# A change to a kernel

A Trainium2 kernel in raw Bass. Each change is traced through the code before it is run; then its result is given, and at the end why.

## The inputs

From the reference program:

~~~python
D_MODEL = 1024
BATCH = 1
SEQ = 1024
DEPTH = 2
GRID_W = 64
CTX_LEN = 256
D_MIX = D_MODEL
CONV_WIDTH = D_MIX // 4
CONV_KERNEL = 31
ATTN_WIDTH = D_MIX // 2
ATTN_HEAD_DIM = 64
ATTN_HEADS = ATTN_WIDTH // ATTN_HEAD_DIM
ATTN_KV_HEADS = 2
ATTN_GROUP = ATTN_HEADS // ATTN_KV_HEADS
ATTN_WINDOW = 128
ATTN_BLOCK = 128
ROPE_THETA = 10000.0
GLA_WIDTH = D_MIX - CONV_WIDTH - ATTN_WIDTH
GLA_HEADS = 4
GLA_DV = GLA_WIDTH // GLA_HEADS
GLA_DK = GLA_DV // 2
GLA_LOW_RANK = 16
GLA_TAU = 16.0
GLA_CHUNK = 64
NORM_EPS = 1e-6
NEG_INF = -1e30
F32 = jnp.float32
IN_COLUMNS = (
    ('a_val', CONV_WIDTH), ('a_glu', CONV_WIDTH), ('a_gate', CONV_WIDTH),
    ('b_q', ATTN_WIDTH), ('b_k', ATTN_KV_HEADS * ATTN_HEAD_DIM), ('b_v', ATTN_KV_HEADS * ATTN_HEAD_DIM), ('b_gate', ATTN_WIDTH),
    ('c_q', GLA_HEADS * GLA_DK), ('c_k', GLA_HEADS * GLA_DK), ('c_v', GLA_WIDTH),
    ('c_lr_f', GLA_LOW_RANK), ('c_lr_b', GLA_LOW_RANK), ('c_gate', GLA_WIDTH),
)
CHUNK = 64
def setup_inputs(seed=0):
    out = dict(first_inputs(seed))
    for name, value in second_inputs(seed + 1).items():
        if name != "x":
            out[name + "_2"] = value
    return out
def setup_inputs(seed=0):
    import zlib
    import numpy as np
    out = dict(_drawn_inputs(seed))
    spreads = {}
    factors = {'norm1_g_2': 4.268,
     'a_vnorm_g_2': 24.273,
     'a_bs_2': 7.157,
     'b_scale_2': 5.646,
     'c_norm_g_2': 8.0,
     'norm2_g_2': 5.067,
     'conv_b_2': 8.0}
    for name, (base, spread) in spreads.items():
        noise = np.random.default_rng([zlib.crc32(name.encode()), seed]).standard_normal(out[name].shape)
        drawn = base * np.exp(spread * noise) if base else spread * noise
        out[name] = jnp.asarray(drawn.astype(out[name].dtype))
    for name, factor in factors.items():
        out[name] = (out[name] * factor).astype(out[name].dtype)
    return out
~~~

## The kernel

This version passes the check below. Parts that the changes do not touch are left out, as marked.

~~~python
import numpy as np
import concourse.bass as bass
from concourse import mybir
from concourse.alu_op_type import AluOpType as ALU
F32 = mybir.dt.float32
F32R = mybir.dt.float32r
ACT = mybir.ActivationFunctionType
AX = mybir.AxisListType.X
P = 128
D = 1024
DT = D // P
S, C = 1024, 256
# ... lines 13 to 19 left out
HD = 64
# ... lines 21 to 26 left out
IN2 = ["sv0", "sv1", "su0", "su1", "x0", "x1"] + [f"{a}{j}" for j in range(4) for a in "qkvg"]
# ... lines 28 to 56 left out
SEQ = stream()
INDEX = {e[:3]: g for g, e in enumerate(SEQ)}
FIRST_CHUNK = np.cumsum([0] + [len(e[4]) for e in SEQ]).tolist()
def masks():
# ... lines 61 to 95 left out
    at, cols = {}, 0
    for n, a in parts:
        at[n] = (cols, a.shape[1])
        cols += a.shape[1]
    return at, np.concatenate([np.asarray(a, np.float32) for _, a in parts], 1)
# ... lines 101 to 115 left out
def two_mixers(nc, xT, cT, w_mod, w_in1, w_out1, w_up, vec1, vec2, vec3, sinks, gla_up,
               w_in2, w_out2, w_ffn, w_down, a_ws, a_bs, b_w, const, rope1, rope2, out, upto=None, dump=None):
    place = {}
    at = [16512]
# ... lines 120 to 149 left out
    at[0] = body
    h2_hi_ = put("h2_hi", DT * S, F32R)
    h2_lo_ = put("h2_lo", DT * S, F32R)
    h2_hi = h2_hi_[:, :].rearrange("p (j t) -> p j t", t=S)
    h2_lo = h2_lo_[:, :].rearrange("p (j t) -> p j t", t=S)
    work2 = at[0]
    n2 = (229368 - work2) // 4
# ... lines 157 to 159 left out
    wk2 = put("wk2", n2, where=work2)
    gw = put("gw", 2 * DT * T, where=body)
    class Area:
        def __init__(self, tensor, start, end):
            self.t, self.at, self.end = tensor, start, end
        def take(self, n):
            self.at += n
            assert self.at <= self.end, (self.at, self.end)
            return self.t[:, self.at - n:self.at]
    def k(name):
        c, n = CONST_AT[name]
        if name in ("dec", "qdec", "kdec"):
            c -= NC1
            return cst2[:, c:c + n]
        if c > NC1:
            c -= 2048
        return cst[:, c:c + n]
    a = Area(wk1, 0, n1)
    n_t, n_h, n_sq = [a.take(T) for _ in range(2)], [a.take(T) for _ in range(2)], [a.take(T) for _ in range(2)]
# ... lines 179 to 182 left out
    cv_u = [a.take(S + C + 4 * PAD) for _ in range(2)]
    cv_a = [a.take(T) for _ in range(2)]
    a = Area(wk1, 0, n1)
    at_kz = [a.take(T) for _ in range(2)]
# ... lines 187 to 190 left out
    at_s = [a.take(640) for _ in range(2)] + [x[:, 6, 0:640], x[:, 7, 0:640]]
    at_pt = [a.take(640) for _ in range(2)]
# ... lines 193 to 195 left out
    gl_g = [a.take(T) for _ in range(2)]
# ... lines 197 to 206 left out
    gl_x1 = [a.take(512) for _ in range(2)]
    gl_x2 = [a.take(256) for _ in range(2)]
    gl_kz = [a.take(1024) for _ in range(2)]
    gl_a = [a.take(512) for _ in range(2)]
    gl_tmp = a.take(512)
    gl_vz = [a.take(512) for _ in range(2)]
    gl_uz = a.take(512)
    gl_s = [a.take(256) for _ in range(6)]
    gl_dec = a.take(4 * NTT)
    gl_sq, gl_rs = gl_la, gl_e
    a = Area(wk2, 0, n2)
    m_t, m_h, m_sq = [a.take(S) for _ in range(2)], [a.take(S) for _ in range(2)], [a.take(S) for _ in range(2)]
    m_rs = a.take(S)
    xold2 = m_t
    a = Area(wk2, 0, n2)
    sg_v = [a.take(S) for _ in range(2)]
    sg_vz_ = a.take(NBLK * 512)
    sg_vz = sg_vz_.rearrange("p (t h e) -> p t h e", h=4, e=P)
# ... lines 225 to 240 stand in the diff
    a = Area(wk2, 2 * g_n * S, n2)
    ff_up = [a.take(S + 2) for _ in range(4)]
    ff_c = [a.take(S) for _ in range(2)]
    psum = [nc.alloc_psum_tensor(f"bank{i}", [P, 512], F32) for i in range(8)]
    scratch = [nc.dram_tensor(f"residual{i}", [P, DT, S], F32, kind="Internal").ap() for i in range(3)]
    names = """raw_in0 raw_in1 params_in x_in cond_in wm_in0 wm_in1 wm_in2 wm_in3 wm_in4 wm_in5 rope_in up_in
        w_split acc_ready acc_free0 acc_free1 acc_free2
# ... lines 248 to 257 left out
        m_tables sg_ready sg_turned sg_col_ready sg_vz_ready sg_sum sg_mixed po_in po_ready po_sum po_mixed
        re_clear re_cs_in re_raw_ready re_rot re_cos re_roped re_vt re_vt_turned re_v_in re_kt re_kd_ready re_kz_ready
# ... lines 260 to 262 left out
    sem = {n: nc.alloc_semaphore(n) for n in names}
# ... lines 264 to 283 left out
    def proj_index(l, name):
        return INDEX[("in1", l, IN1.index(name))]
    def psum_of(q):
        return psum[q % 3]
    with block:
        @block.sync
        def _(sp):
            def load_weights(g):
                kind, l, i, nk, _ = SEQ[g]
                if g >= 2:
                    sp.wait_ge(sem["w_split"], g - 1)
                src = {"in1": w_in1, "out1": w_out1, "in2": w_in2, "out2": w_out2, "up": w_ffn}.get(kind)
                if kind == "down":
                    grp, d = i
                    f0, f1 = GROUPS[grp]
                    src = w_down[l, d, :, f0 * P:f1 * P]
                else:
                    src = src[l, i]
# ... lines 302 to 307 left out
            def load_old(n, src, width, dst):
                if n >= 2:
                    sp.wait_ge(sem["res_ready"], n - 1)
                sp.dma_start(dst[n % 2][:, 0:width], src).then_inc(sem[f"xold_in{n % 2}"], 16)
# ... lines 312 to 322 left out
            for l in layers:
                for i, name in enumerate(IN1):
# ... lines 325 to 338 left out
                for d in range(DT):
                    load_weights(INDEX[("out1", l, d)])
# ... lines 341 to 351 left out
            if not upto or upto[0] == "two":
                sp.wait_ge(sem["fin_ready"], 8)
                sp.dma_start(scratch[1], x2).then_inc(sem["store1"], 16)
                sp.dma_start(cst2, const[:, NC1:NC1 + 2048]).then_inc(sem["m_tables"], 16)
                for l in layers:
                    for i, name in enumerate(IN2):
                        if name == "sv0":
                            sp.wait_ge(sem["h_ready"], 8 * (3 + 2 * l))
                            sp.dma_start(sg_ws, a_ws[l]).then_inc(sem["m_tables"], 16)
                            sp.dma_start(sg_bs, a_bs[l]).then_inc(sem["m_tables"], 16)
                            sp.dma_start(po_w, b_w[l]).then_inc(sem["m_tables"], 16)
                        if name == "q0":
                            sp.wait_ge(sem["po_mixed"], 2 * (l + 1))
                            sp.wait_ge(sem["sg_mixed"], 2 * (l + 1))
                            sp.dma_start(re_cs, rope2).then_inc(sem["re_cs_in"], 16)
                        load_weights(INDEX[("in2", l, i)])
                    if upto and upto[1] == l:
                        break
                    sp.wait_ge(sem["lo_ready"], 16 + 8 * (l + 1))
                    if l == 0:
# ... lines 372 to 374 left out
                    for d in range(DT):
                        load_weights(INDEX[("out2", l, d)])
# ... lines 377 to 379 left out
                    for f in range(NF):
                        load_weights(INDEX[("up", l, 2 * f)])
                        load_weights(INDEX[("up", l, 2 * f + 1)])
                        for d in range(DT if f in AFTER else 0):
                            load_weights(INDEX[("down", l, (AFTER[f], d))])
# ... lines 385 to 404 left out
        def _(pe):
            mm = nc.tensor.matmul
            ident = k("ident")
            def project_as_ready(g, hi, lo, ready, before):
                _, _, _, nk, chunks = SEQ[g]
                pe.wait_ge(sem["w_split"], g + 1)
                wh, wl = w_hi[:, (g % 2) * 1024:], w_lo[:, (g % 2) * 1024:]
                for ci in range(len(chunks)):
                    q = FIRST_CHUNK[g] + ci
                    if q >= 3:
                        pe.wait_ge(sem[f"acc_free{q % 3}"], q // 3)
                for kt in range(nk):
                    ws = slice(kt * P, (kt + 1) * P)
                    pe.wait_ge(sem[ready], before + kt + 1)
                    for ci, (t0, n) in enumerate(chunks):
                        o = psum_of(FIRST_CHUNK[g] + ci)[:, 0:n]
                        mm(o, wh[:, ws], hi[:, kt, t0:t0 + n], start=kt == 0, stop=False)
                        mm(o, wh[:, ws], lo[:, kt, t0:t0 + n], start=False, stop=False)
                        last = mm(o, wl[:, ws], hi[:, kt, t0:t0 + n], start=False, stop=kt == nk - 1)
                        if kt == nk - 1:
                            last.then_inc(sem["acc_ready"], 1)
            def project(g, hi, lo, f0=None, only=None):
                _, _, _, nk, chunks = SEQ[g]
                pe.wait_ge(sem["w_split"], g + 1)
                wh, wl = w_hi[:, (g % 2) * 1024:], w_lo[:, (g % 2) * 1024:]
                for ci, (t0, n) in enumerate(chunks):
                    if only is not None and ci != only:
                        continue
                    q = FIRST_CHUNK[g] + ci
                    if q >= 3:
                        pe.wait_ge(sem[f"acc_free{q % 3}"], q // 3)
                    o = psum_of(q)[:, 0:n]
                    for kt in range(nk):
                        ws = slice(kt * P, (kt + 1) * P)
                        at_ = kt if f0 is None else (f0 + kt) % NG
                        mm(o, wh[:, ws], hi[:, at_, t0:t0 + n], start=kt == 0, stop=False)
                        mm(o, wh[:, ws], lo[:, at_, t0:t0 + n], start=False, stop=False)
                        last = mm(o, wl[:, ws], hi[:, at_, t0:t0 + n], start=False, stop=kt == nk - 1)
                    last.then_inc(sem["acc_ready"], 1)
# ... lines 444 to 460 left out
            for l in layers:
# ... lines 462 to 499 left out
                def scores(i):
                    j, n, g = ATT[l][i]
                    lo, hi, _ = near(n)
# ... lines 503 to 510 left out
                def turn(i):
                    j, n, g = ATT[l][i]
                    lo, hi, _ = near(n)
# ... lines 514 to 518 left out
                def weigh(i):
                    j, n, g = ATT[l][i]
                    lo, hi, _ = near(n)
# ... lines 522 to 533 left out
                for j in range(4):
# ... lines 535 to 543 left out
                    for q in range(FIRST_CHUNK[proj_index(l, f"bg{j}") + 1] - 3, FIRST_CHUNK[proj_index(l, f"bg{j}") + 1]):
                        pe.wait_ge(sem[f"acc_free{q % 3}"], q // 3 + 1)
# ... lines 546 to 578 left out
                def sums(n):
# ... lines 580 to 586 left out
                    mm(psum[5][:, 3 * P:4 * P], k("aftb"), la[:, P:2 * P], start=True, stop=True).then_inc(sem["cum_ready"], 1)
# ... lines 588 to 623 left out
                sums(1)
                within(0)
                for n in range(NTT):
                    if n + 2 < NTT:
                        sums(n + 2)
# ... lines 629 to 631 left out
                def update_back(n):
# ... lines 633 to 635 left out
                    for c in range(2):
                        last = mm(psum[3 + n % 2][:, c * 256:(c + 1) * 256], gl_kdz[:, t, c, 1, :], gl_v[:, t, :], start=True, stop=True)
# ... lines 638 to 641 left out
                for n, t in enumerate(BORD):
                    gt = NTT * l + n
                    pe.wait_ge(sem["sb_ready"], gt + 1)
                    if outs or t < NBLK:
                        if n >= 2:
                            pe.wait_ge(sem["obb_added"], outputs(l, n) - 2)
                        for c in (1, 0):
                            for j in range(2):
                                last = mm(psum[5 + n % 2][:, j * P + c * 64:j * P + (c + 1) * 64],
# ... lines 651 to 657 left out
                for j in range(2):
                    for ci, (t0, w) in enumerate(chunks):
                        b, o = [(3, 0), (4, 0), (5, 0)][ci] if j == 0 else [(6, 0), (7, 0), (5, 256)][ci]
                        last = mm(psum[b][:, o:o + w], k("ones64"), gl_sq[:, j * T + t0:j * T + t0 + w], start=True, stop=True)
# ... lines 662 to 664 left out
                project_as_ready(INDEX[("out1", l, 0)], h_hi, h_lo, "lo_ready", 8 * l)
                for d in range(1, DT):
                    project(INDEX[("out1", l, d)], h_hi, h_lo)
# ... lines 668 to 672 left out
            for l in layers:
                nh = 8 * (3 + 2 * l)
                project_as_ready(INDEX[("in2", l, 0)], h2_hi, h2_lo, "h_ready", nh - 8)
                for i in range(1, 6):
                    project(INDEX[("in2", l, i)], h2_hi, h2_lo)
                pe.wait_ge(sem["sg_ready"], 2 * l + 2)
                for t in range(NBLK):
                    for j in range(2):
# ... lines 681 to 686 stand in the diff
                        for h in (2 * j, 2 * j + 1):
# ... lines 688 to 693 stand in the diff
                        pe.wait_ge(sem["sg_mixed"], 2 * (l + 1))
# ... lines 695 to 701 stand in the diff
                    if name[1] != "4":
                        project(INDEX[("in2", l, IN2.index(name))], h2_hi, h2_lo, only=ci)
                def rotate2(r, m):
                    pe.wait_ge(sem["re_raw_ready"], 2 * r + m + 1)
                    for ci in range(2):
                        last = mm(psum[3 + 2 * m + ci][:, :], k("rot"), re_raw[m][:, ci * 512:(ci + 1) * 512], start=True, stop=True)
                    last.then_inc(sem["re_rot"], 1)
                def turn2(b0, src, signal):
                    for t in range(NBLK):
                        last = nc.tensor.transpose(psum[b0 + t // 4][:, (t % 4) * P:(t % 4 + 1) * P], src[:, t * P:(t + 1) * P], ident)
                    last.then_inc(sem[signal], 1)
                def scores2(m):
                    for g in range(2):
                        for n in range(4):
                            sl = slice((4 * (m % 2) + n) * P, (4 * (m % 2) + n + 1) * P)
                            last = mm(psum[3 + g][:, n * P:(n + 1) * P], re_kz[g][:, sl], re_q[:, sl], start=True, stop=True)
                    last.then_inc(sem["re_scores"], 1)
                def output2(m):
# ... lines 720 to 723 left out
                    for n in range(4):
                        b = 4 * (m % 2) + n
                        o = psum[7][:, n * P:(n + 1) * P]
                        mm(o, re_vz[:, b, 0, :], re_a[:, n * P:(n + 1) * P], start=True, stop=False)
                        last = mm(o, re_vz[:, b, 1, :], re_a[:, 512 + n * P:512 + (n + 1) * P], start=False, stop=b == 0)
                        if b:
                            last = mm(o, re_u[:, (b - 1) * P:b * P], re_qd[:, b * P:(b + 1) * P], start=False, stop=True)
                    last.then_inc(sem["re_ysum"], 1)
                def mean2(m):
                    pe.wait_ge(sem["re_ycopied"], m + 1)
                    if m % 2:
                        pe.wait_ge(sem["re_cent"], m)
                    mm(psum[5][:, :], k("ones64"), re_y[:, (m % 2) * 512:(m % 2 + 1) * 512], start=True, stop=True).then_inc(sem["re_mean"], 1)
                def variance2(m):
                    pe.wait_ge(sem["re_sq_ready"], m + 1)
# ... lines 739 to 746 stand in the diff
                        pe.wait_ge(sem["re_am"], 2 * r)
                    rotate2(r, 0)
                    if r:
                        pe.wait_ge(sem["re_cent"], 2 * r)
# ... lines 751 to 757 left out
                    turn2(3, re_raw[0], "re_vt_turned")
# ... lines 759 to 763 left out
                    for t in range(NBLK):
                        last = mm(psum[5 + t // 4][:, (t % 4) * P:(t % 4 + 1) * P], re_kd[:, t * P:(t + 1) * P],
# ... lines 766 to 782 left out
                project_as_ready(INDEX[("out2", l, 0)], h2_hi, h2_lo, "lo_ready", 16 + 8 * l)
                for d in range(1, DT):
                    project(INDEX[("out2", l, d)], h2_hi, h2_lo)
                    add_square(4 + 2 * l, d - 1, CH_LAT, m_sq)
                add_square(4 + 2 * l, DT - 1, CH_LAT, m_sq)
                for f in range(NF):
                    if f == 0:
                        project_as_ready(INDEX[("up", l, 0)], h2_hi, h2_lo, "h_ready", nh)
                    else:
                        project(INDEX[("up", l, 2 * f)], h2_hi, h2_lo)
                    project(INDEX[("up", l, 2 * f + 1)], h2_hi, h2_lo)
                    if f in AFTER:
# ... lines 795 to 797 left out
                        for d in range(DT):
                            project(INDEX[("down", l, (g, d))], g_hi, g_lo, f0)
# ... lines 800 to 803 left out
        def _(act):
            A = nc.scalar.activation
            steps = [0]
            def link(ins):
                steps[0] += 1
                ins.then_inc(sem["act_step"], 1)
                act.wait_ge(sem["act_step"], steps[0])
            def square(n, j, src, sq):
                if j >= 2 or n:
                    act.wait_ge(sem["sq_used"], 8 * n + j - 1 if j >= 2 else 8 * n)
                A(sq[j % 2][:, 0:src.shape[-1]], src, ACT.Square).then_inc(sem["sq_ready"], 1)
# ... lines 815 to 832 left out
            for l in layers:
# ... lines 834 to 839 left out
                def evacuate(g, out_of, func, scale=1.0):
                    for ci, (t0, w) in enumerate(SEQ[g][4]):
                        q = FIRST_CHUNK[g] + ci
                        act.wait_ge(sem["acc_ready"], q + 1)
                        link(A(out_of(t0, w), psum_of(q)[:, 0:w], func, scale=scale))
                        act.sem_inc(sem[f"acc_free{q % 3}"], 1)
                act.wait_ge(sem["h_ready"], 8 * (l + 1))
                for j in range(2):
# ... lines 848 to 850 left out
                    for ci, (t0, w) in enumerate(SEQ[g][4]):
                        q = FIRST_CHUNK[g] + ci
                        act.wait_ge(sem["acc_ready"], q + 1)
                        link(A(cv_sig[:, t0:t0 + w], psum_of(q)[:, 0:w], ACT.Sigmoid))
                        act.sem_inc(sem[f"acc_free{q % 3}"], 1)
                        act.sem_inc(sem["glu_ready"], 1)
                for j in range(2):
                    g = proj_index(l, f"gate{j}")
                    for ci, (t0, w) in enumerate(SEQ[g][4]):
                        q = FIRST_CHUNK[g] + ci
                        act.wait_ge(sem["acc_ready"], q + 1)
                        link(A(x[:, j, t0:t0 + w], psum_of(q)[:, 0:w], ACT.Silu))
                        act.sem_inc(sem[f"acc_free{q % 3}"], 1)
# ... lines 864 to 886 left out
                for b, (t0, t1) in enumerate([(0, 4), (4, 8), (8, 10)]):
                    src = psum[3 + b][:, 0:(t1 - t0) * P].rearrange("p (t e) -> p t e", e=P)
# ... lines 889 to 892 left out
                def copy_context(i):
# ... lines 894 to 897 left out
                    A(at_s[i % 4][:, 0:C], psum[3][:, 0:C], ACT.Copy).then_inc(sem["sca_copied"], 1)
                def exponentials(i):
                    j, n, g = ATT[l][i]
                    s = ATT0[l] + i
                    lo, hi, _ = near(n)
# ... lines 903 to 910 left out
                def copy_turned(i):
                    s = ATT0[l] + i
                    j, n, g = ATT[l][i]
                    lo, hi, _ = near(n)
# ... lines 915 to 959 left out
                for t in range(NTT):
                    act.wait_ge(sem["turned"], NTT * l + t + 1)
                    A(gl_v[:, t, :], psum[3 + t % 5][:, 0:256], ACT.Copy).then_inc(sem["v_copied"], 1)
# ... lines 963 to 978 left out
                for n, t in enumerate(GORD):
                    if n + 2 < NTT:
                        decays(n + 2)
                    if outs or t < NBLK:
                        act.wait_ge(sem["ob_ready"], outputs(l, n))
                        A(x[:, 6:8, t * P:(t + 1) * P], psum[1][:, 0:256].rearrange("p (j t) -> p j t", t=P), ACT.Copy)\
# ... lines 985 to 991 left out
                for j in range(2):
                    for ci, (t0, w) in enumerate(chunks):
# ... lines 994 to 1001 left out
                for j in range(DT):
                    if j >= 6:
                        act.wait_ge(sem["gmix_ready"], 2 * l + j - 5)
                    A(h_hi[:, j, 0:end], x[:, j, 0:end], ACT.Copy).then_inc(sem["hi_ready"], 1)
# ... lines 1006 to 1010 left out
            def evacuate2(g, dst, func, scale=1.0):
                for ci, (t0, w) in enumerate(SEQ[g][4]):
                    q = FIRST_CHUNK[g] + ci
                    act.wait_ge(sem["acc_ready"], q + 1)
                    link(A(dst[:, t0:t0 + w], psum_of(q)[:, 0:w], func, scale=scale))
                    act.sem_inc(sem[f"acc_free{q % 3}"], 1)
            def final(n):
                for j in range(DT):
                    act.wait_ge(sem["t_ready"], 8 * n + j + 1)
                    link(A(x2[:, j], m_t[j % 2], ACT.Copy))
# ... lines 1021 to 1025 left out
            for l in layers:
                w2 = lambda name, i: v2[:, l * NV2 + V2[name] + i:l * NV2 + V2[name] + i + 1]
                norm(3 + 2 * l, m_rs, CH_LAT)
                rounded(3 + 2 * l, 2 + 2 * l, m_t, h2_hi, [(0, S, 0)], lambda j, r: 0.0)
                act.wait_ge(sem["h_ready"], 8 * (3 + 2 * l))
                for j in range(2):
                    evacuate2(INDEX[("in2", l, j)], sg_v[j], ACT.Gelu_apprx_tanh)
                    act.sem_inc(sem["sg_ready"], 1)
                for j in range(2):
                    evacuate2(INDEX[("in2", l, 2 + j)], x2[:, j], ACT.Gelu_apprx_tanh)
# ... lines 1036 to 1045 stand in the diff
                        last = A(x2[:, 2 + j, ci * 512:(ci + 1) * 512], psum[3 + ci][:, :], ACT.Copy, scale=w2("bs", j))
# ... lines 1047 to 1058 stand in the diff
                        act.wait_ge(sem["re_mixed"], m - 1)
                    A(re_y[:, (m % 2) * 512:(m % 2 + 1) * 512], psum[7][:, :], ACT.Copy).then_inc(sem["re_ycopied"], 1)
                def square2(m):
                    act.wait_ge(sem["re_cent"], m + 1)
                    if m:
                        act.wait_ge(sem["re_var"], m)
                    A(re_sq, re_y[:, (m % 2) * 512:(m % 2 + 1) * 512], ACT.Square).then_inc(sem["re_sq_ready"], 1)
                def inverse_deviation(m):
                    act.wait_ge(sem["re_var"], m + 1)
                    if m:
# ... lines 1069 to 1078 stand in the diff
                    act.wait_ge(sem["re_cos"], 2 * r + 1)
                    take(f"v{j}", 0, re_raw[0])
                    take(f"v{j}", 1, re_raw[0])
                    act.sem_inc(sem["re_vt"], 1)
                    take(f"g{j}", 0, x2[:, 4 + j], ACT.Silu)
                    act.wait_ge(sem["re_vt_turned"], r + 1)
                    act.wait_ge(sem["re_clear"], l + 1)
                    for b in range(2):
                        src = psum[3 + b][:, :].rearrange("p (t e) -> p t e", e=P)
                        A(re_v[:, b * 512:(b + 1) * 512], psum[3 + b][:, :], ACT.Copy)
                        for g in range(2):
                            last = A(re_vz[:, 4 * b:4 * b + 4, g, g * HD:(g + 1) * HD], src[:, :, g * HD:(g + 1) * HD], ACT.Copy)
                    last.then_inc(sem["re_v_in"], 1)
                    take(f"g{j}", 1, x2[:, 4 + j], ACT.Silu)
                    if j < 3:
                        take(f"q{j + 1}", 0, re_raw[0])
                    copy_output(2 * r)
                    if j < 3:
                        take(f"q{j + 1}", 1, re_raw[0])
                        act.sem_inc(sem["re_raw_ready"], 1)
                    copy_output(2 * r + 1)
                    square2(2 * r)
                    if j < 3:
                        act.wait_ge(sem["re_rot"], 2 * r + 2)
                        act.wait_ge(sem["re_cos"], 2 * r + 2)
                        take(f"k{j + 1}", 0, re_raw[1])
                    inverse_deviation(2 * r)
                    square2(2 * r + 1)
                    if j < 3:
                        take(f"k{j + 1}", 1, re_raw[1])
                        act.sem_inc(sem["re_raw_ready"], 1)
# ... lines 1110 to 1113 left out
                for j in range(DT):
                    A(h2_hi[:, j], x2[:, j], ACT.Copy).then_inc(sem["hi_ready"], 1)
# ... lines 1116 to 1119 left out
                rounded(4 + 2 * l, 3 + 2 * l, m_t, h2_hi, [(0, S, 0)], lambda j, r: 0.0)
                act.wait_ge(sem["h_ready"], 8 * (4 + 2 * l))
                act.wait_ge(sem["ff_pads"], l + 1)
                def up(f):
# ... lines 1124 to 1126 left out
                    for m in range(2):
                        evacuate2(INDEX[("up", l, 2 * f + m)], ff_up[2 * (f % 2) + m][:, 2:], ACT.Copy)
                    act.sem_inc(sem["ff_up_ready"], 1)
                for f in range(NF):
# ... lines 1131 to 1135 left out
                    A(g_hi[:, f % NG], ff_c[1], ACT.Copy).then_inc(sem["ff_hi"], 1)
# ... lines 1137 to 1142 left out
        def _(dve):
            V = nc.vector
            steps = [0]
            def link(ins):
                steps[0] += 1
                ins.then_inc(sem["dve_step"], 1)
                dve.wait_ge(sem["dve_step"], steps[0])
# ... lines 1150 to 1184 left out
            for l in layers:
# ... lines 1186 to 1197 left out
                for j in range(2):
                    g = proj_index(l, f"val{j}")
                    nq = len(SEQ[g][4])
                    for ci, (t0, w) in enumerate(SEQ[g][4]):
                        q = FIRST_CHUNK[g] + ci
                        dve.wait_ge(sem["glu_ready"], GLU0[l] + j * nq + ci + 1)
                        dve.wait_ge(sem["acc_ready"], q + 1)
                        off = PAD + t0 if t0 < S else 3 * PAD + t0
                        link(V.tensor_tensor(cv_u[j][:, off:off + w], psum_of(q)[:, 0:w], cv_sig[:, t0:t0 + w], ALU.mult))
                        dve.sem_inc(sem[f"acc_free{q % 3}"], 1)
                    dve.sem_inc(sem["u_ready"], 1)
                for j in range(2):
                    for i in range(CK):
                        for (o, u0, w) in [(0, 0, S), (S, S + 2 * PAD, C)][:1 if l else 2]:
                            src = cv_u[j][:, u0 + i:u0 + i + w]
                            dst = cv_a[j][:, o:o + w]
# ... lines 1214 to 1342 left out
                for n, t in enumerate(GORD):
# ... lines 1344 to 1347 left out
                    if outs or t < NBLK:
# ... lines 1349 to 1355 left out
                        link(V.tensor_tensor(gl_a[n % 2], gl_a[n % 2], gl_tmp, ALU.add))
# ... lines 1357 to 1367 left out
                for n, t in enumerate(BORD):
                    if n + 1 < NTT:
                        states_back(n + 1)
                    if outs or t < NBLK:
                        ts = slice(t * P, (t + 1) * P)
                        dve.wait_ge(sem["obb_ready"], outputs(l, n))
                        V.tensor_tensor(x[:, 6:8, ts], psum[5 + n % 2][:, 0:256].rearrange("p (j t) -> p j t", t=P), x[:, 6:8, ts], ALU.add)\
# ... lines 1375 to 1384 left out
                for j in range(DT):
                    dve.wait_ge(sem["hi_ready"], 8 * l + j + 1)
                    V.tensor_tensor(h_lo[:, j, 0:end], x[:, j, 0:end], h_hi[:, j, 0:end].bitcast(F32), ALU.subtract)\
                     .then_inc(sem["lo_ready"], 1)
                for d in range(DT):
                    n = 8 * l + d
                    g = INDEX[("out1", l, d)]
                    dve.wait_ge(sem[f"xold_in{n % 2}"], 16 * (n // 2 + 1))
                    for ci, (t0, w) in enumerate(SEQ[g][4]):
                        q = FIRST_CHUNK[g] + ci
                        c = 48 * l + 2 * (16 + d) + (t0 >= S)
                        dve.wait_ge(sem["acc_ready"], q + 1)
                        link(V.scalar_tensor_tensor(x[:, d, t0:t0 + w], psum_of(q)[:, 0:w], mod[:, c:c + 1],
                                                    xold1[n % 2][:, t0:t0 + w], ALU.mult, ALU.add))
                        dve.sem_inc(sem[f"acc_free{q % 3}"], 1)
# ... lines 1400 to 1403 left out
            for l in layers:
                w2 = lambda name, i: v2[:, l * NV2 + V2[name] + i:l * NV2 + V2[name] + i + 1]
                norm(3 + 2 * l, 2 + 2 * l, x2, m_t, m_rs, [(0, S, 0)], lambda j, r: w2("g1", j), h2_hi, h2_lo, lambda j, r: 0.0)
                dve.wait_ge(sem["h_ready"], 8 * (3 + 2 * l))
                dve.wait_ge(sem["m_tables"], 16 + 48 * (l + 1))
                link(V.memset(sg_vz_, 0.0))
# ... lines 1410 to 1415 stand in the diff
                    src = psum[3 + t // 2][:, (t % 2) * 256:(t % 2 + 1) * 256].rearrange("p (h e) -> p h e", e=HD)
                    for o in range(2):
                        last = V.tensor_scalar(sg_vz[:, t, o:4:2, o * HD:(o + 1) * HD], src[:, o:4:2, :], sg_col[:, t:t + 1], None, ALU.mult)
                last.then_inc(sem["sg_vz_ready"], 1)
                for j in range(2):
                    dve.wait_ge(sem["sg_sum"], 2 * l + j + 1)
                    for hf in range(2):
                        tv = sg_tmp.rearrange("p (n t) -> p n t", t=P)
                        link(V.scalar_tensor_tensor(tv, psum[3 + 2 * j + hf][:, :].rearrange("p (n t) -> p n t", t=P), w2("vn", j),
                                                    sg_bs[:, j * P:(j + 1) * P].unsqueeze(1).broadcast_to([P, 4, P]), ALU.mult, ALU.add))
# ... lines 1426 to 1447 stand in the diff
                    for m, dst in enumerate((re_q, re_k)):
                        dve.wait_ge(sem["re_rot"], 2 * r + m + 1)
                        dve.wait_ge(sem["re_cos"], 2 * r + m + 1)
                        for ci in range(2):
                            sl = slice(ci * 512, (ci + 1) * 512)
                            b = psum[3 + 2 * m + ci][:, :]
                            link(V.tensor_tensor(b, b, re_cs[:, S + ci * 512:S + (ci + 1) * 512], ALU.mult))
                            link(V.tensor_tensor(dst[:, sl], dst[:, sl], b, ALU.add))
# ... lines 1456 to 1469 left out
                    for n in range(1, NBLK - 1):
                        link(V.scalar_tensor_tensor(re_u[:, n * P:(n + 1) * P], re_u[:, (n - 1) * P:n * P], k("gam")[:, j:j + 1],
                                                    re_u[:, n * P:(n + 1) * P], ALU.mult, ALU.add))
# ... lines 1473 to 1483 left out
                    for hf in range(2):
# ... lines 1485 to 1487 left out
                        link(V.tensor_tensor(ys, ys, psum[5][:, :], ALU.subtract))
# ... lines 1489 to 1499 left out
                for j in range(DT):
                    dve.wait_ge(sem["hi_ready"], 16 + 8 * l + j + 1)
                    V.tensor_tensor(h2_lo[:, j], x2[:, j], h2_hi[:, j].bitcast(F32), ALU.subtract).then_inc(sem["lo_ready"], 1)
                for d in range(DT):
# ... lines 1504 to 1506 left out
                    for ci, (t0, w) in enumerate(SEQ[g][4]):
                        q = FIRST_CHUNK[g] + ci
                        dve.wait_ge(sem["acc_ready"], q + 1)
                        link(V.tensor_tensor(x2[:, d, t0:t0 + w], psum_of(q)[:, 0:w], xold2[n % 2][:, t0:t0 + w], ALU.add))
                        dve.sem_inc(sem[f"acc_free{q % 3}"], 1)
# ... lines 1512 to 1517 left out
                for f in range(NF):
# ... lines 1519 to 1523 left out
                    def add_down(count):
                        for _, (d, ci) in zip(range(count), adds):
                            q, (t0, w) = FIRST_CHUNK[INDEX[("down", l, (AFTER[f], d))]] + ci, CH_LAT[ci]
                            dve.wait_ge(sem["acc_ready"], q + 1)
                            link(V.tensor_tensor(x2[:, d, t0:t0 + w], psum_of(q)[:, 0:w], x2[:, d, t0:t0 + w], ALU.add))
                            dve.sem_inc(sem[f"acc_free{q % 3}"], 1)
# ... lines 1530 to 1553 left out
        def _(pool):
            G = nc.gpsimd
            steps = [0]
            def link(ins):
                steps[0] += 1
                ins.then_inc(sem["pool_step"], 1)
                pool.wait_ge(sem["pool_step"], steps[0])
            def split_weights(g):
                kind, l, i, nk, _ = SEQ[g]
                o = (g % 2) * 1024
                sl = slice(o, o + nk * P)
                pool.wait_ge(sem[f"raw_in{g % 2}"], 16 * (g // 2 + 1))
                if g >= 2:
                    pool.wait_ge(sem["acc_ready"], FIRST_CHUNK[g - 1])
                link(G.tensor_copy(w_hi[:, sl], raw[:, sl]))
                link(G.tensor_tensor(w_lo[:, sl], raw[:, sl], w_hi[:, sl].bitcast(F32), ALU.subtract))
                pool.sem_inc(sem["w_split"], 1)
            for l in layers:
                for i in range(6):
                    split_weights(proj_index(l, IN1[i]))
                split_weights(proj_index(l, "bk"))
# ... lines 1575 to 1590 left out
                split_weights(proj_index(l, "bv"))
                cosines(5 * l)
                for j in range(4):
                    split_weights(proj_index(l, f"q{j}"))
                    split_weights(proj_index(l, f"bg{j}"))
                    cosines(5 * l + 1 + j)
                for name in IN1[16:]:
                    split_weights(proj_index(l, name))
# ... lines 1599 to 1601 left out
                for n, t in enumerate(GORD):
# ... lines 1603 to 1620 left out
                    pool.sem_inc(sem["gvz_ready"], 1)
                if upto and upto[0] == "in" and upto[1] == l:
                    return
                for d in range(DT):
                    split_weights(INDEX[("out1", l, d)])
# ... lines 1626 to 1632 stand in the diff
                link(G.memset(re_kz[0][HD:P, :], 0.0))
                link(G.memset(re_kz[1][0:HD, :], 0.0))
                link(G.memset(re_vz_, 0.0))
                pool.sem_inc(sem["re_clear"], 1)
                pool.wait_ge(sem["re_cs_in"], 16 * (l + 1))
                w2i = lambda name: INDEX[("in2", l, IN2.index(name))]
                def cosines2(r, m, dst):
                    pool.wait_ge(sem["re_raw_ready"], 2 * r + m + 1)
                    if r:
                        pool.wait_ge(sem["re_ysum"], 2 * r)
                    link(G.tensor_tensor(dst, re_raw[m], re_cs[:, 0:S], ALU.mult))
# ... lines 1644 to 1651 stand in the diff
                    cosines2(r, 1, re_k)
                    if j < 3:
                        split_weights(w2i(f"q{j + 1}"))
                    pool.wait_ge(sem["re_roped"], 2 * r + 2)
                    for g in range(2):
# ... lines 1657 to 1660 left out
                    if j < 3:
                        split_weights(w2i(f"k{j + 1}"))
                if upto and upto[1] == l:
                    return
                for d in range(DT):
                    split_weights(INDEX[("out2", l, d)])
                for f in range(NF):
                    split_weights(INDEX[("up", l, 2 * f)])
                    split_weights(INDEX[("up", l, 2 * f + 1)])
                    for d in range(DT if f in AFTER else 0):
                        split_weights(INDEX[("down", l, (AFTER[f], d))])
_NAMES = ["xT", "cT", "w_mod", "w_in1", "w_out1", "w_up", "vec1", "vec2", "vec3", "sinks", "gla_up",
          "w_in2", "w_out2", "w_ffn", "w_down", "a_ws", "a_bs", "b_w", "const", "rope1", "rope2"]
def lay_out(v):
    f = lambda a: np.ascontiguousarray(a, dtype=np.float32)
    def tiles(w, cols):
        w = np.asarray(w)
        out = np.zeros((w.shape[0], len(cols), P, w.shape[1] // P, P), np.float32)
        for i, c in enumerate(cols):
# ... lines 1680 to 1742 left out
~~~

## The check

Each version is built for the chip and then run in the instruction-level simulator with its race detector on. The run must end, and the outputs must be finite and agree with the reference within bounds. A version can fail by a data race, a semaphore race, a deadlock, NaN or inf, wrong values, a read of memory that it has not written, or a refusal by the build. The simulator fills memory that was never written with NaN and refuses most reads of bytes that still belong to an earlier tile. The race detector takes semaphore waits and drains, with what follows from them, as order. Queue order serves between TensorE's matmuls and transposes, except in the row-tile case below; on another engine it does not order a compute instruction's write after an earlier compute instruction's read, whatever the distance. It also counts as data races, when nothing orders them, two engines on one PSUM bank and 32-partition quadrant, reads included; two matmuls from different row tiles of one tiling mode into one bank and quadrant; and two Pool instructions in which different Q7 cores both read or both write the same 16 partitions, the cores being counted from each operand's start partition. A wait on an engine's compute instruction covers its earlier compute instructions. Most reads of SBUF or PSUM bytes last written under another tensor's name are refused, padding included.

## Change 1, to the kernel above

~~~diff
--- before.py
+++ after.py
@@ -225,16 +225,18 @@
     sg_sq, sg_ws, sg_bs, sg_tmp, sg_col = a.take(256), a.take(512), a.take(256), a.take(512), a.take(8)
     po_x = [a.take(S + 16) for _ in range(2)]
     po_s = [a.take(S + 16) for _ in range(2)]
-    po_p, po_w = a.take(S), a.take(256)
+    po_p, po_w = [a.take(S) for _ in range(2)], a.take(256)
+    assert a.at <= n2 - 2 * S
+    re_raw = [wk2[:, n2 - 2 * S:n2 - S], wk2[:, n2 - S:n2]]
     a = Area(wk2, 0, n2)
     re_cs, re_q, re_k = a.take(2 * S), a.take(S), a.take(S)
-    re_raw = [a.take(S) for _ in range(2)]
     re_kz = [a.take(S) for _ in range(2)]
     re_v, re_vz_ = a.take(S), a.take(2 * S)
     re_vz = re_vz_.rearrange("p (t g e) -> p t g e", g=2, e=P)
     re_kd, re_qd, re_y = a.take(S), a.take(S), a.take(S)
     re_a, re_u = a.take(S), a.take(S)
     re_sq, re_rs = a.take(512), a.take(512)
+    assert a.at <= n2 - 2 * S
     g_n = NG
     g_hi = put("g_hi", g_n * S, F32R, where=work2)[:, :].rearrange("p (f t) -> p f t", t=S)
     g_lo = put("g_lo", g_n * S, F32R, where=work2 + g_n * S * 4)[:, :].rearrange("p (f t) -> p f t", t=S)
@@ -681,6 +683,7 @@
                         o = (t % 2) * 256 + j * P
                         last = nc.tensor.transpose(psum[3 + t // 2][:, o:o + P], sg_v[j][:, t * P:(t + 1) * P], ident)
                 last.then_inc(sem["sg_turned"], 1)
+                project(INDEX[("in2", l, IN2.index("q0"))], h2_hi, h2_lo)
                 pe.wait_ge(sem["sg_vz_ready"], l + 1)
                 for j in range(2):
                     for n in range(NBLK):
@@ -688,6 +691,7 @@
                             last = mm(psum[3 + 2 * j + n // 4][:, (n % 4) * P:(n % 4 + 1) * P], sg_vz[:, n, h, :],
                                       sg_ws[:, h * P:(h + 1) * P], start=h % 2 == 0, stop=h % 2 == 1)
                     last.then_inc(sem["sg_sum"], 1)
+                project(INDEX[("in2", l, IN2.index("k0"))], h2_hi, h2_lo)
                 for j in range(2):
                     pe.wait_ge(sem["po_ready"], 2 * l + j + 1)
                     if j == 0:
@@ -695,7 +699,7 @@
                     else:
                         pe.wait_ge(sem["po_mixed"], 2 * l + 1)
                     for ci in range(2):
-                        last = mm(psum[3 + ci][:, :], po_w[:, j * P:(j + 1) * P], po_p[:, ci * 512:(ci + 1) * 512], start=True, stop=True)
+                        last = mm(psum[3 + ci][:, :], po_w[:, j * P:(j + 1) * P], po_p[j][:, ci * 512:(ci + 1) * 512], start=True, stop=True)
                     last.then_inc(sem["po_sum"], 1)
                 pe.wait_ge(sem["po_mixed"], 2 * (l + 1))
                 def part(name, ci):
@@ -739,8 +743,6 @@
                     if m % 2:
                         pe.wait_ge(sem["re_sd"], m)
                     mm(psum[6][:, :], k("ones64"), re_sq, start=True, stop=True).then_inc(sem["re_var"], 1)
-                for name in ("q0", "k0"):
-                    project(INDEX[("in2", l, IN2.index(name))], h2_hi, h2_lo)
                 for j in range(4):
                     r = 4 * l + j
                     if r:
@@ -1036,10 +1038,20 @@
                 for j in range(2):
                     evacuate2(INDEX[("in2", l, 4 + j)], po_x[j][:, 16:], ACT.Copy)
                     act.sem_inc(sem["po_in"], 1)
+                def take(name, ci, dst, func=ACT.Copy):
+                    g = INDEX[("in2", l, IN2.index(name))]
+                    q, (t0, w) = FIRST_CHUNK[g] + ci, SEQ[g][4][ci]
+                    act.wait_ge(sem["acc_ready"], q + 1)
+                    link(A(dst[:, t0:t0 + w], psum_of(q)[:, 0:w], func))
+                    act.sem_inc(sem[f"acc_free{q % 3}"], 1)
                 act.wait_ge(sem["sg_turned"], l + 1)
                 for t in range(NBLK):
                     link(A(sg_sq, psum[3 + t // 2][:, (t % 2) * 256:(t % 2 + 1) * 256], ACT.Square, accum_out=sg_col[:, t:t + 1]))
                 A(sg_col, sg_col, ACT.Sqrt, bias=EPS, scale=1.0 / 256).then_inc(sem["sg_col_ready"], 1)
+                for m, name in enumerate(("q0", "k0")):
+                    for ci in range(2):
+                        take(name, ci, re_raw[m])
+                    act.sem_inc(sem["re_raw_ready"], 1)
                 for j in range(2):
                     act.wait_ge(sem["po_sum"], 2 * l + j + 1)
                     for ci in range(2):
@@ -1047,12 +1059,6 @@
                     last.then_inc(sem["po_mixed"], 1)
                 act.wait_ge(sem["po_mixed"], 2 * (l + 1))
                 act.wait_ge(sem["sg_mixed"], 2 * (l + 1))
-                def take(name, ci, dst, func=ACT.Copy):
-                    g = INDEX[("in2", l, IN2.index(name))]
-                    q, (t0, w) = FIRST_CHUNK[g] + ci, SEQ[g][4][ci]
-                    act.wait_ge(sem["acc_ready"], q + 1)
-                    link(A(dst[:, t0:t0 + w], psum_of(q)[:, 0:w], func))
-                    act.sem_inc(sem[f"acc_free{q % 3}"], 1)
                 def copy_output(m):
                     act.wait_ge(sem["re_ysum"], m + 1)
                     if m >= 2:
@@ -1069,10 +1075,6 @@
                         act.wait_ge(sem["re_mixed"], m)
                     link(A(re_rs, psum[6][:, :], ACT.Ln, bias=EPS))
                     A(re_rs, re_rs, ACT.Exp, scale=-0.5).then_inc(sem["re_sd"], 1)
-                for m, name in enumerate(("q0", "k0")):
-                    for ci in range(2):
-                        take(name, ci, re_raw[m])
-                    act.sem_inc(sem["re_raw_ready"], 1)
                 for j in range(4):
                     r = 4 * l + j
                     act.wait_ge(sem["re_rot"], 2 * r + 1)
@@ -1410,6 +1412,20 @@
                 link(V.memset(sg_ws.rearrange("p (h t) -> p h t", t=P)[64:P, :, 0:64], 0.0))
                 for b in po_x + po_s:
                     V.memset(b[:, 0:16], 0.0)
+                for j in range(2):
+                    dve.wait_ge(sem["po_in"], 2 * l + j + 1)
+                    sums = [po_x[j]]
+                    for d in range(2 if j == 0 else 4):
+                        src, dst = sums[-1], po_s[d % 2]
+                        link(V.tensor_tensor(dst[:, 16:], src[:, 16:], src[:, 16 - 2 ** d:16 - 2 ** d + S], ALU.add))
+                        sums.append(dst)
+                    for g in range(2):
+                        rs_ = slice(g * 64, (g + 1) * 64)
+                        sm = sums[-2 + g]
+                        link(V.scalar_tensor_tensor(po_p[j][rs_, :], sm[rs_, 16:], k("winv")[rs_, j:j + 1], po_x[j][rs_, 16:], ALU.mult, ALU.subtract))
+                        link(V.tensor_tensor(po_p[j][rs_, 0:16], sm[rs_, 16:32], k("cinv")[rs_, j * 16:(j + 1) * 16], ALU.mult))
+                        link(V.tensor_tensor(po_p[j][rs_, 0:16], po_p[j][rs_, 0:16], po_x[j][rs_, 16:32], ALU.subtract))
+                    dve.sem_inc(sem["po_ready"], 1)
                 dve.wait_ge(sem["sg_col_ready"], l + 1)
                 link(V.reciprocal(sg_col, sg_col))
                 for t in range(NBLK):
@@ -1426,22 +1442,6 @@
                         xs = x2[:, j, hf * 512:(hf + 1) * 512]
                         link(V.tensor_tensor(xs, xs, sg_tmp, ALU.mult))
                     dve.sem_inc(sem["sg_mixed"], 1)
-                for j in range(2):
-                    dve.wait_ge(sem["po_in"], 2 * l + j + 1)
-                    if j:
-                        dve.wait_ge(sem["po_sum"], 2 * l + j)
-                    sums = [po_x[j]]
-                    for d in range(2 if j == 0 else 4):
-                        src, dst = sums[-1], po_s[d % 2]
-                        link(V.tensor_tensor(dst[:, 16:], src[:, 16:], src[:, 16 - 2 ** d:16 - 2 ** d + S], ALU.add))
-                        sums.append(dst)
-                    for g in range(2):
-                        rs_ = slice(g * 64, (g + 1) * 64)
-                        sm = sums[-2 + g]
-                        link(V.scalar_tensor_tensor(po_p[rs_, :], sm[rs_, 16:], k("winv")[rs_, j:j + 1], po_x[j][rs_, 16:], ALU.mult, ALU.subtract))
-                        link(V.tensor_tensor(po_p[rs_, 0:16], sm[rs_, 16:32], k("cinv")[rs_, j * 16:(j + 1) * 16], ALU.mult))
-                        link(V.tensor_tensor(po_p[rs_, 0:16], po_p[rs_, 0:16], po_x[j][rs_, 16:32], ALU.subtract))
-                    dve.sem_inc(sem["po_ready"], 1)
                 dve.wait_ge(sem["re_cs_in"], 16 * (l + 1))
                 for j in range(4):
                     r = 4 * l + j
@@ -1626,7 +1626,7 @@
                 if upto and upto[0] == "layer" and upto[1] == l:
                     return
             for l in layers:
-                for i in range(7):
+                for i in range(8):
                     split_weights(INDEX[("in2", l, i)])
                 pool.wait_ge(sem["po_mixed"], 2 * (l + 1))
                 pool.wait_ge(sem["sg_mixed"], 2 * (l + 1))
@@ -1644,8 +1644,6 @@
                     pool.sem_inc(sem["re_cos"], 1)
                 for j in range(4):
                     r = 4 * l + j
-                    if j == 0:
-                        split_weights(w2i("k0"))
                     split_weights(w2i(f"v{j}"))
                     cosines2(r, 0, re_q)
                     split_weights(w2i(f"g{j}"))
~~~

### Trace

1. Hunks in order.
   - Layout: `po_p` becomes two buffers, `re_raw` moves to the last 2·S columns of `wk2`, and two asserts are added.
   - PE: `project(q0)` goes between the `sg_turned` signal and the `sg_vz_ready` wait. `project(k0)` goes after the `sg_sum` matmuls. `po_p[j]` feeds banks 3 and 4. The old q0/k0 projections are removed.
   - ACT: `take` and the q0/k0 evacuations into `re_raw` move ahead of the `po_sum` loop, and so ahead of the `po_mixed`/`sg_mixed` waits.
   - DVE: the `po_in` pooling block moves ahead of the `sg_col_ready` wait. It loses `dve.wait_ge(sem["po_sum"], 2 * l + j)` and writes `po_p[j]`.
   - Pool: `range(7)` becomes `range(8)`, and the `j == 0` split of k0 goes.
   - The SP block is not altered.

2. Space. The old `re_` area takes 2S+S+S (`re_cs`, `re_q`, `re_k`), 2S raw, 2S `re_kz`, 3S (`re_v`, `re_vz_`), 3S (`re_kd`, `re_qd`, `re_y`), 2S (`re_a`, `re_u`) and 1024 for `re_sq` and `re_rs`. That is 17S, so `n2` ≥ 17S. Without the raw buffers `a.at` is 15S, so the second assert holds. The `sg`/`po` area is 2S, plus 8·512 = 4S assuming NBLK = 8 (S/P), plus 256+512+256+512+8 = 1544, plus 4(S+16), plus 2S+256. The total is 12S + 1864, under 14S. It also stays under the `re_raw` tail at 15S or later. Both asserts hold.

3. Does the early write of `re_raw` hit live `sg`/`po` data? By step 2 the tail begins at `n2 - 2 * S` ≥ 15S = 15360, and the `sg`/`po` buffers end at 14152. The two are disjoint, and `re_raw` is still part of `wk2`, so the name does not change.

4. DVE hunk: the removed `po_sum` wait kept `po_p` from being overwritten before PE's j=0 matmuls had read it. With two buffers, j=1 writes `po_p[1]`, so that hazard is gone within one layer. `po_s` is reused by j=1 only after linked j=0 operations.

5. DVE neighbours: four `V.memset(b[:, 0:16], 0.0)` carry no `link`. The next instruction is the d=0 `tensor_tensor`, which reads `src[:, 15:15 + S]` of `po_x[0]`, so column 15 comes from the first memset. Only `dve.wait_ge(sem["po_in"], 2 * l + j + 1)` stands between them, and that signal comes from ACT's write of columns 16 onward. It does not cover the memset. Formerly `link(V.reciprocal(sg_col, sg_col))` stood between and covered it. The Trainium skill's VectorE page says the DRAIN does not make a same-engine read-after-write safe without a semaphore, though it records one intervening DVE operation as removing the effect. Here three other memsets intervene. This is a possible data race, depending on whether the detector accepts that distance.

6. The later reads of `po_s` borders (d=1 reads `po_s[0][:, 14:16]`) follow the d=0 `link`, whose wait covers the earlier memsets. The j=1 read of `po_x[1]` is likewise covered.

7. PE hunk, l=0: who supplies the q0 weights to the moved `project`? Let g be `INDEX[("in2", 0, 6)]`; `IN2` puts q0 at index 6, after sv0, sv1, su0, su1, x0, x1. `project` begins with `pe.wait_ge(sem["w_split"], g + 1)`. The count g+1 comes from Pool's `split_weights(g)`, which first does `pool.wait_ge(sem[f"raw_in{g % 2}"], 16 * (g // 2 + 1))`. That count needs the SP load of tile g.

8. SP, untouched by the diff, at name "q0":
   `sp.wait_ge(sem["po_mixed"], 2 * (l + 1))`
   `sp.wait_ge(sem["sg_mixed"], 2 * (l + 1))`
   then `re_cs`, and only then `load_weights(INDEX[("in2", l, i)])`. For l=0 both semaphores must reach 2 before the q0 load is issued. The six earlier loads go out without this condition.

9. Who raises `po_mixed`? ACT does, with `last.then_inc(sem["po_mixed"], 1)` after `act.wait_ge(sem["po_sum"], 2 * l + j + 1)`. `po_sum` is raised by PE's `po_w`/`po_p[j]` matmuls, which stand after `project(q0)` and `project(k0)` in PE's stream. PE is stopped at q0's `w_split` wait, so `po_sum` stays 0. Independently, ACT now runs `take("q0", 0, re_raw[0])` before that loop, waiting for `acc_ready` of q0's first chunk, which PE has not issued.

10. Who raises `sg_mixed`? DVE does, after `sg_sum` ≥ 1. PE's `sg_sum` matmuls also follow `project(q0)`, so `sg_mixed` stays 0 as well. DVE finishes the pooling, raises `po_ready` to 2, can scale `sg_vz`, and then stops at `sg_sum`.

11. Could a surplus count let any wait through? Lines 302–307, which finish `load_weights`, are left out, but the printed numbering needs one 16-count per tile of each parity: `16 * (g // 2 + 1)` for tile g. The tiles before q0 give only 16·(g//2). The printed `split_weights` raises `w_split` once per tile, so it stands at g after x1. No printed line loads q0 elsewhere.

12. The cycle in layer 0: SP waits for `po_mixed` = 2 (now 0), Pool for `raw_in` of q0, PE for `w_split` = g+1 (now g), and ACT for `acc_ready` of q0. In the earlier order PE and ACT reached q0 only after their own waits on `po_mixed` = 2, so SP was released first.

13. Remaining places. Pool's `range(8)` keeps the order q0, k0, v0, matching SP's load order. `project(k0)` and the `take` calls keep the chunk numbering of `SEQ`, so banks 0–2 rotate as before. Neither breaks the cycle.

14. Ranking. The four-way wait is closed on every schedule in the first layer of the second mixer, and no printed line opens it. The unlinked memset of step 5 occurs earlier in the run but rests on how the detector treats distance. The forecast is a deadlock, with a data race as the alternative.

Verdict before the run: it deadlocks (chance of passing: 2 in 100).

### Result

The version failed with a data race.

~~~text
RaceCondition: Single-core race (core 0)
READ(wk2_67) without proper synchronization with prior op WRITE(wk2_67) which is DVE instruction #1657, but this READ is only synchronized with DVE instructions through #1656.
Prior Instruction I-27998 : DVE Memset wait:S[dve_step]>=960 out=[dt.float32@wk2_67_set+7688:[[17470, 128], [1, 16]]] mode=Const constant=0 
Current Instruction I-28003 : DVE TensorTensor wait:S[po_in]>=1 out=[dt.float32@wk2_67_set+9784:[[17470, 128], [1, 1024]]] in=[dt.float32@wk2_67_set+7704:[[17470, 128], [1, 1024]], dt.float32@wk2_67_set+7703:[[17470, 128], [1, 1024]]] op=AluOpType.add  update:S[dve_step]++1
~~~

## Trying a fix

The message shows DVE instruction #1657, the memset at wk2+7688, unordered before I-28003, whose second input starts at 7703. Step 5 found this pair: `po_x[0]` starts at 7688, and column 15 is the missing border. The repair must link the memsets; steps 8 to 12 give a deadlock hidden behind it, so the SP gate moves to `v0` too.

~~~diff
--- before.py
+++ after.py
@@ -363,5 +363,5 @@
                             sp.dma_start(sg_bs, a_bs[l]).then_inc(sem["m_tables"], 16)
                             sp.dma_start(po_w, b_w[l]).then_inc(sem["m_tables"], 16)
-                        if name == "q0":
+                        if name == "v0":
                             sp.wait_ge(sem["po_mixed"], 2 * (l + 1))
                             sp.wait_ge(sem["sg_mixed"], 2 * (l + 1))
@@ -1412,5 +1412,5 @@
                 link(V.memset(sg_ws.rearrange("p (h t) -> p h t", t=P)[64:P, :, 0:64], 0.0))
                 for b in po_x + po_s:
-                    V.memset(b[:, 0:16], 0.0)
+                    link(V.memset(b[:, 0:16], 0.0))
                 for j in range(2):
                     dve.wait_ge(sem["po_in"], 2 * l + j + 1)
~~~

Each border memset is now waited for before the pooling reads it. SP loads q0 and k0 before it waits for `po_mixed` and `sg_mixed`, so PE can reach both sums; `re_cs` still lands after those waits, and Pool asks for it only after splitting k0. No count changes. The remaining risk is a left-out line that relies on the old `re_` layout or on the old tail of `wk2`, which looks smaller than the chance of a clean run. Chance of passing: 85 in 100.

The patched version passed the check.

The run confirms that the two edits together pass; the patched version was not run on a chip. It does not prove the SP hunk alone, nor show the deadlock. The patch cures the race with three waits more than needed: one on the last memset covers the others. "No count changes" is false: `dve_step` rises by four more in each layer. SP still holds back the load of v0 until both mixes end.

## Why change 1 failed

The deciding rule is the check's: between compute instructions queue order serves only TensorE's matmuls and transposes, so on DVE a wait or a drain has to order the read. Before the change `link(V.reciprocal(sg_col, sg_col))` stood between and covered the memsets. On a chip, the Trainium skill's VectorE page calls a same-engine read-after-write unsafe without a semaphore, but measured that one intervening DVE operation removes the stale read. Three memsets intervene, so likely only the checker objects to this pair. If so, the four links of the patch only quiet the check, and the SP hunk is the part that a chip would need.

The trace in hindsight. Step 5 left the pair "a possible data race, depending on whether the detector accepts that distance". That was the error: the check names waits and drains as order, so three memsets in between count for nothing and the race was certain. Step 14 repeated that doubt and forecast the deadlock, although it rightly placed the race earlier in the run, which should have decided the ranking: x0's evacuation raises `po_in` and waits for nothing of q0, so DVE runs the add whether or not SP, Pool, PE and ACT have reached their stop.

The second fault, steps 7 to 12, holds on the printed lines, though no run shows that deadlock. The patched version does not have it: `if name == "v0":` lets SP load q0 and k0, the two tiles that PE projects before its pooling matmuls, ahead of the waits. The space totals hold: 12S + 1864 is 14152, and the message's row of 17470 puts the tail at 15422.

To carry over. When a block moves ahead on VectorE, list which linked instruction used to cover each unlinked write that it reads; under this checker intervening DVE instructions give no order without a wait or a drain. Rank a certain race met early above a later deadlock.
